# A change to a kernel

A Trainium2 kernel in raw Bass. Each change is traced through the code before it is run; then its result is given, and at the end why.

## The inputs

From the reference program:

~~~python
D_MODEL = 1024
BATCH = 1
SEQ = 512
DEPTH = 2
DEC_BATCH = 8
DEC_SEQ = 8
PAST_LEN = 4096
PAGE_SIZE = 128
N_A_LAYERS = DEPTH // 2
N_B_LAYERS = DEPTH - N_A_LAYERS
D_RNN = D_MODEL
RG_BLOCKS = 8
RG_BLOCK_W = D_RNN // RG_BLOCKS
CONV_W = 4
RG_C = 8.0
HEAD_DIM = 64
N_HEADS = D_MODEL // HEAD_DIM
N_KV_HEADS = 4
GROUP = N_HEADS // N_KV_HEADS
WINDOW = 128
ROPE_THETA = 10000.0
N_KEYS = 128
N_EXPERTS = N_KEYS * N_KEYS
PEER_HEADS = 8
PEER_TOPK = 16
D_KEY = 256
PEER_CHUNK = 128
EPS = 1e-6
kernel_name = 'yoco_rglru_swa_sink_peer_step'
_drawn_inputs = setup_inputs
def setup_inputs(seed: int = 0) -> dict:
    key = jax.random.key(seed)
    ks = jax.random.split(key, 32)
    f32 = jnp.float32
    def nrm(k, shape, scale):
        return jax.random.normal(k, shape, f32) * scale
    def gain(k, shape):
        return 1.0 + 0.02 * jax.random.normal(k, shape, f32)
    na, nb = N_A_LAYERS, N_B_LAYERS
    a0 = jax.random.uniform(ks[10], (na, D_RNN), f32, 0.9, 0.999)
    return {
        'x_prompt': nrm(ks[0], (BATCH, SEQ, D_MODEL), 1.0),
        'x_sample': nrm(ks[1], (DEC_BATCH, DEC_SEQ, D_MODEL), 1.0),
        'state_conv': nrm(ks[2], (na, DEC_BATCH, CONV_W - 1, D_RNN), 1.0),
        'state_h': nrm(ks[3], (na, DEC_BATCH, D_RNN), 0.5),
        'cache_k': nrm(ks[4], (DEC_BATCH, WINDOW, N_KV_HEADS, HEAD_DIM), 1.0),
        'cache_v': nrm(ks[5], (DEC_BATCH, WINDOW, N_KV_HEADS, HEAD_DIM), 1.0),
        'rg_norm': gain(ks[6], (na, D_MODEL)),
        'rg_w_in': nrm(ks[7], (na, D_MODEL, 2 * D_RNN), D_MODEL ** -0.5),
        'rg_conv_w': nrm(ks[8], (na, CONV_W, D_RNN), CONV_W ** -0.5),
        'rg_conv_b': nrm(ks[9], (na, D_RNN), 0.02),
        'rg_wa': nrm(ks[11], (na, RG_BLOCKS, RG_BLOCK_W, RG_BLOCK_W), RG_BLOCK_W ** -0.5),
        'rg_ba': nrm(ks[12], (na, D_RNN), 0.02),
        'rg_wx': nrm(ks[13], (na, RG_BLOCKS, RG_BLOCK_W, RG_BLOCK_W), RG_BLOCK_W ** -0.5),
        'rg_bx': nrm(ks[14], (na, D_RNN), 0.02),
        'rg_lambda': jnp.log(a0) - jnp.log1p(-a0),
        'rg_w_out': nrm(ks[15], (na, D_RNN, D_MODEL), D_RNN ** -0.5),
        'kv_norm': gain(ks[16], (D_MODEL,)),
        'w_kv': nrm(ks[17], (D_MODEL, 2 * N_KV_HEADS * HEAD_DIM), D_MODEL ** -0.5),
        'attn_norm': gain(ks[18], (nb, D_MODEL)),
        'w_q': nrm(ks[19], (nb, D_MODEL, N_HEADS * HEAD_DIM), D_MODEL ** -0.5),
        'sinks': nrm(ks[20], (nb, N_HEADS), 1.0),
        'w_o': nrm(ks[21], (nb, N_HEADS * HEAD_DIM, D_MODEL), (N_HEADS * HEAD_DIM) ** -0.5),
        'ffn_norm': gain(ks[22], (DEPTH, D_MODEL)),
        'peer_wq': nrm(ks[23], (DEPTH, D_MODEL, PEER_HEADS * D_KEY), D_MODEL ** -0.5),
        'peer_subkeys': nrm(ks[24], (DEPTH, 2, N_KEYS, D_KEY // 2), (D_KEY // 2) ** -0.5),
        'peer_u': nrm(ks[25], (DEPTH, N_EXPERTS, D_MODEL), D_MODEL ** -0.5),
        'peer_v': nrm(ks[26], (DEPTH, N_EXPERTS, D_MODEL), 0.1),
        'final_norm': gain(ks[27], (D_MODEL,)),
    }
def setup_inputs(seed=0):
    import zlib
    import numpy as np
    out = dict(_drawn_inputs(seed))
    spreads = {}
    factors = {'rg_ba': 8.0,
     'rg_bx': 7.859,
     'kv_norm': 2.856,
     'attn_norm': 8.0,
     'sinks': 12.006,
     'ffn_norm': 5.47,
     'final_norm': 9.624}
    for name, (base, spread) in spreads.items():
        noise = np.random.default_rng([zlib.crc32(name.encode()), seed]).standard_normal(out[name].shape)
        drawn = base * np.exp(spread * noise) if base else spread * noise
        out[name] = __import__('jax').numpy.asarray(drawn.astype(out[name].dtype))
    for name, factor in factors.items():
        out[name] = (out[name] * factor).astype(out[name].dtype)
    return out
~~~

## The kernel

This version passes the check below. Parts that the changes do not touch are left out, as marked.

~~~python
from contextlib import ExitStack
import concourse.bass as bass
from concourse import mybir
F32 = mybir.dt.float32
F32R = mybir.dt.float32r
U32 = mybir.dt.uint32
ALU = mybir.AluOpType
ACT = mybir.ActivationFunctionType
X = mybir.AxisListType.X
P = 128
D = 1024
NC = D // P
TP, NB, TS = 512, 8, 8
T = TP + NB * TS
# ... lines 15 to 18 left out
GRP = NH // NKV
WIN = 128
NQB = TP // WIN
PH, TOPK = 8, 16
KEYS = 128
DN = 384
ND = DN // P
GB = 32
NGB = DN // GB
NA = KEYS * DN // TP
SMP = NB * TS
S0 = SMP
S1 = P
ROWS = 8
GATH = 2 * (S0 + S1)
EPS = 1e-6
BIG = -3.0e38
C_ID, C_IOTA, C_FOLD = 0, P, 2 * P
C_COS = C_FOLD + SMP
# ... lines 38 to 48 left out
P_SINK = P_H0 + NC * NB
P_SKS = P_SINK + NH
P_SK = P_SKS + 1
P_N = P_SK + 4 * KEYS
# ... lines 53 to 57 left out
    if w in (W_A, W_X):
        return D_A + NC * (w - W_A + 1)
    return w + 1 + 2 * (NC - 1)
# ... lines 61 to 94 stand in the diff
def after(name, l, n):
    return PER_LAYER[name] * l + n
class Chain:
    def __init__(self, eng, sem):
        self.eng, self.sem, self.n = eng, sem, 0
    def did(self, ins):
        ins.then_inc(self.sem, 1)
        self.n += 1
    def settle(self):
        self.eng.wait_ge(self.sem, self.n)
class Span:
    def __init__(self, nc, at, end):
        self.nc, self.at, self.end = nc, at, end
    def take(self, name, shape, dt=F32):
        size = 4
        for n in shape[1:]:
            size *= n
        t = self.nc.alloc_sbuf_tensor_at(name, shape, dt, offset=self.at, align_bytes=32)
        self.at += -(-size // 32) * 32
        assert self.at <= self.end, (name, self.at, self.end)
        return t
SB_LO, SB_HI = 16512, 229344
def decoder(nc, xin, consts, params, wts, wv, stconv, kcT, kc, vc, uT, u, v,
            yT, convP, hOut, kNew, vNewP, vNewS, kKeep, vKeep, convS, gate_dram, s_dram):
    with ExitStack() as ctx:
        sems = {}
        def sem(name):
            if name not in sems:
                sems[name] = ctx.enter_context(nc.semaphore(name))
            return sems[name]
        ps = ctx.enter_context(nc.psum_tensor("ps", [P, 8, 512], F32))
# ... lines 126 to 128 left out
        prm = base.take("prm", [P, P_N])
# ... lines 130 to 142 left out
        ident = cst[:, C_ID:C_ID + P]
        iota = cst[:, C_IOTA:C_IOTA + P]
        fold = cst[:, C_FOLD:C_FOLD + SMP]
        st = Span(nc, x_at, xn_at)
        ig = st.take("ig", [P, NC, T])
        dec = st.take("dec", [P, NC, T])
        st = Span(nc, free_at, SB_HI)
# ... lines 150 to 157 left out
        st = Span(nc, x_at, xn_at)
# ... lines 159 to 161 left out
        st = Span(nc, free_at, SB_HI)
# ... lines 163 to 172 left out
        st = Span(nc, rot_at, wv_at)
        pss = st.take("pss", [P, NB, WIN + TS])
        pssT = st.take("pssT", [P, NB, P])
        st = Span(nc, wv_at, SB_HI)
# ... lines 177 to 180 left out
        st = Span(nc, free_at, SB_HI)
# ... lines 182 to 184 left out
        pgate = st.take("pgate", [P, S0 + S1])
        sring = st.take("sring", [P, 4, 2, DN])
        slotT = st.take("slotT", [P, 3, DN])
        slot = st.take("slot", [P, 2, 3, P])
        exs = st.take("exs", [P, 2, PH])
        top_at = st.at
        sv = st.take("sv", [P, 4, 2 * PH, TOPK])
        si = st.take("si", [P, 4, 2 * PH, TOPK], U32)
        svS = st.take("svS", [P, PH, TOPK])
        siS = st.take("siS", [P, PH, TOPK], U32)
        cv = st.take("cv", [P, PH, TOPK])
        ci = st.take("ci", [P, PH, TOPK], U32)
        cab = st.take("cab", [P, 2, PH, TOPK], U32)
        cabf = st.take("cabf", [P, 2, PH, TOPK])
        cand = st.take("cand", [P, PH, TOPK * TOPK])
        cand2 = st.take("cand2", [P, PH, TOPK * TOPK])
        gblk_at = st.at
        gblk = st.take("gblk", [P, 2, KEYS, GB])
        st = Span(nc, top_at, gblk_at)
        hotA = st.take("hotA", [P, HOTS, KEYS])
# ... lines 205 to 213 stand in the diff
        hl = st.take("hl", [P, 3, DN], F32R)
        more_at = st.at
        raw2 = st.take("raw2", [P, 4, NC, P])
        low2 = Span(nc, more_at, SB_HI).take("low2", [P, 4, NC, P], F32R)
        rowsA = Span(nc, xn_at, free_at).take("rowsA", [P, ROWS // 2, D])
        st = Span(nc, x_at, xn_at)
        ytok = st.take("ytok", [P, ND, D])
# ... lines 221 to 229 left out
        def halves(lo):
            return ps[:, lo:lo + 2, 0:H2]
        def two(ap):
            return ap.rearrange("p (h t) -> p h t", h=2)
        def sbank(u):
            return ps[:, 4 * (u % 2):4 * (u % 2) + 2, :]
        def dbank(d):
            return 2 * (d % 2)
        def wide(b):
            return ps[:, b:b + 2, :].rearrange("p b n -> p (b n)")
# ... lines 240 to 246 stand in the diff
        block = ctx.enter_context(nc.Block())
        @block.sync
        def _(spq):
            for h in range(2):
                spq.dma_start(xT[:, 4 * h:4 * h + 4], xin[:, 4 * h:4 * h + 4]).then_inc(sem(f"x_loaded{h}"), 16)
            spq.dma_start(prm[:, :], params).then_inc(sem("params_loaded"), 16)
            def load_weights(lo, hi):
                for w in range(lo, hi):
                    if w - 2 in (W_A, W_X):
                        spq.wait_ge(sem("tile_done"), tiles_made(w - 2))
                    elif w >= 2:
                        spq.wait_ge(sem("w_split"), splits_made(w - 2))
                    spq.dma_start(raw[:, w % 2], wts[w]).then_inc(sem(f"w_loaded{w % 2}"), 16)
            def experts(l):
                w_end, d_end = (W_K, W_N)[l], (D_K, D_N)[l]
                def load_gates(g):
                    spq.dma_start(gt[:, g % 2], gate_dram[l].rearrange("b p (g n) -> p b g n", n=GE * GB)[:, :, g]
# ... lines 264 to 307 left out
            spq.wait_ge(sem("d_free"), D_A)
            spq.dma_start(convP, xpre[:, :, TP:TP + CW - 1]).then_inc(sem("states_out"), 16)
# ... lines 310 to 323 left out
            spq.dma_start(kNew, kR[:, :, TP - WIN:T]).then_inc(sem("out_done"), 16)
# ... lines 325 to 337 left out
        def _(pool):
# ... lines 339 to 342 left out
            def split_weights(lo, hi):
                for w in range(lo, hi):
# ... lines 345 to 357 left out
                    if W_PQ0 <= w < W_K or w >= W_PQ1:
                        pool.wait_ge(sem("qh_ready"), w + 1 - (W_PQ0 if w < W_K else W_PQ1 - 2 * PH))
# ... lines 360 to 365 left out
                    pool.wait_ge(sem("wh_ready"), n + 1 - (2 * PH if w >= W_K else 0))
# ... lines 367 to 399 left out
        def _(act):
# ... lines 401 to 413 left out
            def high_weight(l, f):
# ... lines 415 to 417 left out
                act.activation(high[:, w % 2], raw[:, w % 2], ACT.Copy).then_inc(sem("qh_ready"), 1)
            def split_x(k):
                for c in range(NC):
                    act.wait_ge(sem("x_whole"), k * NC + c + 1)
                    act.activation(xh[:, c], xn[:, c], ACT.Copy).then_inc(sem("xh_ready"), 1)
            def rg_lru():
# ... lines 424 to 429 left out
                for f in range(NC):
                    act.wait_ge(sem("tile_done"), D_IN + f + 1)
                    act.activation(two(gate[:, f]), halves(dbank(f)), ACT.Gelu_apprx_tanh
                                   ).then_inc(sem("d_free"), 1)
                act.wait_ge(sem("pad_ready"), 1)
                act.wait_ge(sem("st_loaded"), 16)
                for f in range(NC):
# ... lines 437 to 442 left out
                    act.activation(xpreS[:, f, :, CW - 1:],
                                   ps[:, b + 1, TP - H2:H2].rearrange("p (b s) -> p b s", b=NB),
                                   ACT.Copy).then_inc(sem("d_free"), 1)
                for k, (d0, dst, bias) in enumerate(((D_A, rg, P_BA), (D_X, ig, P_BX))):
                    for f in range(NC):
                        act.wait_ge(sem("tile_done"), d0 + f + 1)
                        act.activation(two(dst[:, f]), halves(dbank(d0 + f)), ACT.Sigmoid,
                                       bias=prm[:, bias + f:bias + f + 1]).then_inc(sem("d_free"), 1)
                act.wait_ge(sem("d_free"), D_OUT)
# ... lines 452 to 462 left out
                split_x(X_OUT)
            def queries(l):
# ... lines 465 to 473 stand in the diff
                    if f + 2 < 2 * PH:
                        high_weight(l, f + 2)
                    else:
                        high_tile(l, f + 2 - 2 * PH)
                    if f >= 3:
                        act.wait_ge(sem("sc_done"), after("sc_done", l, f - 2))
                    act.activation(two(qT[:, f % 3]), halves(dbank(d0 + f)), ACT.Copy).then_inc(sem("d_free"), 1)
                    if f:
                        copy_scores(f - 1)
                high_tile(l, 2)
                copy_scores(2 * PH - 1)
            def high_tile(l, m):
                if m < KEYS:
                    act.wait_ge(sem(f"t_loaded{m % 4}"), 16 * (l * KEYS // 4 + m // 4 + 1))
                else:
                    act.wait_ge(sem(f"v_loaded{m % 8}"), 16 * (l * KEYS // 8 + (m - KEYS) // 8 + 1))
                if m >= 3:
                    act.wait_ge(sem("mm_done"), after("mm_done", l, m - 2))
                elif m:
                    act.wait_ge(sem("tile_done"), (D_K, D_N)[l] - 2 + m)
                act.activation(high[:, (m + 2) % 3], tile_raw(m), ACT.Copy).then_inc(sem("hi_ready"), 1)
            def hidden(l):
# ... lines 496 to 499 left out
                def copy_slots(t):
                    act.wait_ge(sem("turned"), after("turned", l, t + 1))
                    act.activation(slotT[:, :, t * P:(t + 1) * P],
                                   ps[:, TURN, 0:3 * P].rearrange("p (a t) -> p a t", a=3),
                                   ACT.Copy).then_inc(sem("slot_ready"), 1)
                def weigh_ones(g):
                    act.wait_ge(sem("ones_made"), after("ones_made", l, g + 1))
                    for i in range(4):
                        n, k = 4 * g + i, (4 * g + i) % HOTS
                        ins = act.activation(hotB[:, k], hotB[:, k], ACT.Copy, scale=slotT[:, 2, n:n + 1])
                    ins.then_inc(sem("hot"), 1)
                def copy_gates(g):
                    b = g * 4 // GB
                    if g * 4 % GB == 0 and b >= 2:
                        act.wait_ge(sem(f"g_stored{b % 2}"), after("g_stored", l, 16 * (b // 2)))
                    act.wait_ge(sem("g_done"), after("g_done", l, g + 1))
                    act.activation(gblk[:, b % 2, :, g * 4 % GB:g * 4 % GB + 4],
                                   ps[:, 2 + g % 2, :].rearrange("p (t k) -> p k t", t=4),
                                   ACT.Copy).then_inc(sem("g_copied"), 1)
                def store_gates(b):
                    act.wait_ge(sem("g_copied"), after("g_copied", l, (b + 1) * GB // 4))
# ... lines 521 to 523 left out
                for m in range(KEYS):
                    p = m // 2
                    act.wait_ge(sem("mm_done"), after("mm_done", l, m + 1))
                    if m % 2 == 0 and p >= 4:
# ... lines 528 to 556 stand in the diff
                    if n >= 3:
                        act.wait_ge(sem("mm_done"), after("mm_done", l, KEYS + n - 2))
                    act.activation(hh[:, n % 3], sring[:, n // 2 % 4, n % 2], ACT.Copy
# ... lines 560 to 562 left out
                for n in range(KEYS):
                    if n + 2 < KEYS:
                        high_hidden(n + 2)
                    if n + 3 < KEYS:
                        high_tile(l, KEYS + n + 3)
                    if n == PHID1_AT:
                        act.wait_ge(sem("row_used"), after("row_used", l, S0 + S1))
                        act.activation(phid[:, S0:], phid[:, S0:], ACT.Gelu).then_inc(sem("phid_ready"), 1)
                act.wait_ge(sem("mm_done"), after("mm_done", l, 2 * KEYS))
                for c in (0, 2):
                    act.activation(ytok[:, c], wide(YC[c]), ACT.Copy).then_inc(sem("y_copied"), 1)
# ... lines 574 to 584 left out
            def attention():
# ... lines 586 to 603 left out
                for u in range(NQB * NKV):
# ... lines 605 to 607 left out
                    act.activation(prT[:, u % 2].rearrange("p (b j) k -> p b (j k)", b=2), ps[:, 2:4, :],
                                   ACT.Copy).then_inc(sem("prT_ready"), 1)
# ... lines 610 to 616 left out
                act.activation(pssN[:, :, :].rearrange("p (b j) k -> p b (j k)", b=2), ps[0:TS, 6:8, :],
                               ACT.Copy).then_inc(sem("pssT_ready"), 1)
# ... lines 619 to 632 left out
        def _(dve):
            chain = Chain(dve, sem("dve_chain"))
# ... lines 635 to 659 left out
            def add_residual(d0):
                for f in range(NC):
                    dve.wait_ge(sem("tile_done"), d0 + f + 1)
                    dve.tensor_tensor(two(xT[:, f]), two(xT[:, f]), halves(dbank(d0 + f)), ALU.add
                                      ).then_inc(sem("d_free"), 1)
            def rg_lru():
# ... lines 666 to 684 left out
                for f in range(NC):
                    dve.wait_ge(sem("pre_copied"), f + 1)
                    dve.wait_ge(sem("d_free"), D_IN + NC + f + 1)
# ... lines 688 to 703 left out
                for f in range(NC):
                    dve.wait_ge(sem("d_free"), D_X + f + 1)
# ... lines 706 to 735 left out
                chain.did(dve.tensor_copy(hlast[:, :, 0:1], rg[:, :, TP - 1:TP]))
                dve.tensor_copy(hlast[:, :, 1:1 + NB],
                                rg[:, :, TP:T].rearrange("p c (b s) -> p c b s", b=NB)[:, :, :, TS - 1]
                                ).then_inc(sem("hlast_ready"), 1)
                add_residual(D_OUT)
                dve.wait_ge(sem("d_free"), D_PQ0)
# ... lines 742 to 748 stand in the diff
                chain.settle()
                for t in range(4):
                    chain.did(dve.max_index(si[:, t, j, 0:8], sv[:, t, j, 0:8], b[:, t]))
                    chain.did(dve.match_replace(sc2[:, t], sv[:, t, j, 0:8], b[:, t], BIG))
                chain.settle()
                for t in range(4):
                    ins = dve.max(sv[:, t, j, 8:16], sc2[:, t])
                    if t < 3:
                        chain.did(ins)
                ins.then_inc(sem("sc_read"), 1)
                chain.settle()
# ... lines 760 to 782 stand in the diff
                    nonlocal rows_done
                    for k in range(rows_done, min(rows_done + n, GATH)):
                        c = k % (S0 + S1)
                        row = row_slot(k)
                        if k == S0 + S1:
                            dve.wait_ge(sem("phid_ready"), after("phid_ready", l, 1))
                            chain.did(dve.tensor_tensor(phid[:, 0:S0], phid[:, 0:S0], pgate[:, 0:S0], ALU.mult))
                            chain.settle()
                        if k == S0 + S1 + S0:
                            dve.wait_ge(sem("phid_ready"), after("phid_ready", l, 2))
                            chain.did(dve.tensor_tensor(phid[:, S0:], phid[:, S0:], pgate[:, S0:], ALU.mult))
                            dve.wait_ge(sem("row_used"), after("row_used", l, k))
                            chain.did(dve.tensor_copy(accS0[:, :], wide(ACC)))
                            chain.settle()
                        dve.wait_ge(sem(f"row_loaded{k % ROWS}"), 16 * (GATH // ROWS * l + k // ROWS + 1))
                        if k < S0 + S1:
                            if k == 0:
                                dve.wait_ge(sem("xs_done"), after("xs_done", l, 1))
                            dve.scalar_tensor_tensor(row, row, 1.0, wide(XS0 if k < S0 else XS1), ALU.mult, ALU.mult,
                                                     accum_out=phid[:, c:c + 1]).then_inc(sem("row_used"), 1)
                        elif c in (0, S0):
                            dve.tensor_scalar(wide(ACC), row, phid[:, c:c + 1], None, ALU.mult
                                              ).then_inc(sem("row_used"), 1)
                        else:
                            dve.wait_ge(sem("row_used"), after("row_used", l, k))
                            dve.scalar_tensor_tensor(wide(ACC), row, phid[:, c:c + 1], wide(ACC), ALU.mult, ALU.add
                                                     ).then_inc(sem("row_used"), 1)
                    rows_done = min(rows_done + n, GATH)
                def by_head(ap):
                    return ap.rearrange("p (h k) -> p h k", k=TOPK)
                def best_pairs(svt, sit, nh, g, ex, ia, ib, free=None, between=None):
                    c, c2 = cand[:, 0:nh], cand2[:, 0:nh]
                    s4 = svt.rearrange("p (h a) k -> p h a k", a=2)
                    sif, sb = keyP[:, 0:2 * nh * TOPK], by_head(sbP[:, 0:nh * TOPK])
                    chain.did(dve.tensor_copy(sb, s4[:, :, 1]))
                    chain.did(dve.tensor_copy(by_head(sif), sit))
                    chain.settle()
                    chain.did(dve.tensor_tensor(
                        c.rearrange("p h (i j) -> p h i j", i=TOPK),
                        s4[:, :, 0].unsqueeze(3).broadcast_to([P, nh, TOPK, TOPK]),
                        sb.unsqueeze(2).broadcast_to([P, nh, TOPK, TOPK]), ALU.add))
                    chain.settle()
                    for h in range(nh):
                        chain.did(dve.max(cv[:, h, 0:8], c[:, h]))
                        if g and h % 4 == 3:
                            dots(1)
                    chain.settle()
                    for h in range(nh):
                        chain.did(dve.max_index(ci[:, h, 0:8], cv[:, h, 0:8], c[:, h]))
                        chain.did(dve.match_replace(c2[:, h], cv[:, h, 0:8], c[:, h], BIG))
                        if g and h % 2:
                            dots(1)
                    chain.settle()
                    for h in range(nh):
                        chain.did(dve.max(cv[:, h, 8:16], c2[:, h]))
                        if g and h % 4 == 3:
                            dots(1)
# ... lines 840 to 842 left out
                    if free:
                        dve.wait_ge(sem(free[0]), free[1])
                    dve.tensor_tensor(ex, cv[:, 0:nh], cv[:, 0:nh, 0:1].broadcast_to([P, nh, TOPK]),
# ... lines 846 to 852 stand in the diff
                    chain.did(dve.tensor_scalar(cab[:, 1, 0:nh], ci[:, 0:nh], TOPK - 1, None, ALU.bitwise_and))
                    chain.settle()
                    for a in range(2):
                        chain.did(dve.tensor_copy(cabf[:, a, 0:nh], cab[:, a, 0:nh]))
                    chain.settle()
                    f4 = sif.rearrange("p (h a k) -> p h a k", a=2, k=TOPK)
                    eq = [b_.rearrange("p h (k i) -> p h k i", k=TOPK) for b_ in (c, c2)]
                    for a in range(2):
                        chain.did(dve.tensor_tensor(
                            eq[a], cabf[:, a, 0:nh].unsqueeze(3).broadcast_to([P, nh, TOPK, TOPK]),
                            iotaP[:, 0:TOPK].unsqueeze(1).unsqueeze(1).broadcast_to([P, nh, TOPK, TOPK]),
                            ALU.is_equal))
                        dots(g)
                    chain.settle()
                    for a in range(2):
                        chain.did(dve.tensor_tensor(
                            eq[a], eq[a], f4[:, :, a].unsqueeze(2).broadcast_to([P, nh, TOPK, TOPK]),
                            ALU.mult))
                        dots(g)
                    chain.settle()
                    for a in range(2):
# ... lines 874 to 880 stand in the diff
                def normalise(n, nh, ex):
                    dve.wait_ge(sem("ex_out"), after("ex_out", l, n))
# ... lines 883 to 886 left out
                    return dve.tensor_tensor(ex, ex, exs[:, 1, 0:nh].unsqueeze(2).broadcast_to([P, nh, TOPK]),
                                             ALU.mult)
                def normalise_sparse():
                    chain.did(normalise(2, PH // 2, by_head(pgate[:, 0:S0])))
                    chain.did(normalise(2, PH, by_head(pgate[:, S0:])))
                def normalise_dense(t):
                    normalise(t + 3, PH, by_head(slot[:, t % 2, 2])).then_inc(sem("slots"), 1)
                def dense_pairs(t, between):
                    s = slot[:, t % 2]
                    best_pairs(sv[:, t], si[:, t], PH, 1, by_head(s[:, 2]), by_head(s[:, 0]), by_head(s[:, 1]),
                               ("turned", after("turned", l, t - 1)) if t >= 2 else None, between)
                def one_hots(t):
                    dve.wait_ge(sem("slot_ready"), after("slot_ready", l, t + 1))
                    for g in range(t * P // 4, (t + 1) * P // 4):
# ... lines 901 to 903 left out
                        for a, hot in enumerate((hotA, hotB)):
                            ins = dve.tensor_tensor(
# ... lines 906 to 912 stand in the diff
                    dve.wait_ge(sem(f"s_loaded{n // 2 % 4}"), 16 * (l * KEYS // 8 + n // 8 + 1))
                    dve.wait_ge(sem(f"gt_loaded{n // GE % 2}"), after("gt_loaded", l, 16 * (n // GE // 2 + 1)))
                    hb = sring[:, n // 2 % 4, n % 2].rearrange("p (b t) -> p b t", b=NGB)
                    dve.tensor_tensor(hb, hb, gt[:, n // GE % 2, :, n % GE * GB:(n % GE + 1) * GB], ALU.mult
# ... lines 917 to 922 left out
                    dve.wait_ge(sem("consts_loaded"), 16)
                def low_tile(m):
# ... lines 925 to 943 stand in the diff
                for t in range(ND):
                    one_hots(t)
                dots(DOTS_UP - 3 - rows_done)
                for n in range(3):
                    gate_hidden(n)
# ... lines 949 to 951 left out
                dots(DOTS_UP - rows_done)
                for n in range(KEYS):
                    if n + 3 < KEYS:
                        gate_hidden(n + 3)
                    dots(1)
# ... lines 957 to 959 left out
                    dots(n % 2)
                dots(GATH)
                dve.wait_ge(sem("mm_done"), after("mm_done", l, 2 * KEYS))
                dve.tensor_copy(ytok[:, 1], wide(YC[1])).then_inc(sem("y_copied"), 1)
                dve.wait_ge(sem("row_used"), after("row_used", l, GATH))
                dve.tensor_copy(accS1[:, :], wide(ACC)).then_inc(sem("a_copied"), 1)
# ... lines 966 to 974 left out
            def rope(d0, n, dst):
                for f in range(n):
# ... lines 977 to 980 left out
                    dve.tensor_tensor(two(rc[:, r]), halves(dbank(d)), two(atc[:, 0:T]), ALU.mult
                                      ).then_inc(sem("d_free"), 1)
                    chain.settle()
                    dve.wait_ge(sem("d_free"), d + 1)
# ... lines 985 to 987 left out
            def attention():
# ... lines 989 to 1004 left out
                def scale_max(u):
                    n, kv = divmod(u, NKV)
                    p, m = pr[:, u % 2], sm[:, u % 2]
                    lo = 0 if n else WIN
# ... lines 1009 to 1021 left out
                    sk = prm[:, P_SINK + kv * GRP:P_SINK + (kv + 1) * GRP]
# ... lines 1023 to 1102 left out
                dve.wait_ge(sem("d_free"), D_PQ1)
# ... lines 1104 to 1114 left out
        def _(pe):
# ... lines 1116 to 1124 left out
            def project_tile(w0, d0, f, k):
                i, w, d = f % 2, w0 + f, d0 + f
                pe.wait_ge(sem("w_split"), splits_made(w))
                if d >= 2:
                    pe.wait_ge(sem("d_free"), d - 1)
# ... lines 1130 to 1137 left out
            def project(w0, d0, n, k):
                for f in range(n):
                    project_tile(w0, d0, f, k)
            def rg_gates():
                for w, d0 in ((W_A, D_A), (W_X, D_X)):
                    pe.wait_ge(sem(f"w_loaded{w % 2}"), 16 * (w // 2 + 1))
                    for f in range(NC):
                        d = d0 + f
                        pe.wait_ge(sem("xc_ready"), f + 1)
                        pe.wait_ge(sem("d_free"), d - 1)
                        for h in range(2):
                            ins = pe.matmul(ps[:, dbank(d) + h, 0:H2], raw[:, w % 2, f],
                                            xc[:, f, h * H2:(h + 1) * H2], start=True, stop=True)
                        ins.then_inc(sem("tile_done"), 1)
            def experts(l):
                w0, d0 = (W_PQ0, W_PQ1)[l], (D_PQ0, D_PQ1)[l]
                def scores(j):
                    pe.wait_ge(sem("d_free"), d0 + j + 1)
                    if j >= 2:
                        pe.wait_ge(sem("sc_copied"), after("sc_copied", l, j - 1))
                    sk = prm[:, P_SK + (2 * l + j % 2) * KEYS:P_SK + (2 * l + j % 2 + 1) * KEYS]
# ... lines 1159 to 1166 stand in the diff
                    if m >= 2:
                        pe.wait_ge(sem("g_up"), after("g_up", l, m - 1))
                    a, b = high[:, (m + 2) % 3], low[:, m % 4]
                    for c in range(NC):
                        for k, (w, x) in enumerate(((a, xh), (a, xl), (b, xh))):
                            ins = pe.matmul(ps[:, m % 2, 0:DN], w[:, c], x[:, c, 0:DN],
                                            start=(c == 0 and k == 0), stop=(c == NC - 1 and k == 2))
                    ins.then_inc(sem("mm_done"), 1)
                def sparse_x():
                    for e in range(2):
                        for c in range(NC):
                            pe.matmul(ps[e * SMP:(e + 1) * SMP, XS0 + c // 4, (c % 4) * P:(c % 4 + 1) * P],
                                      xn[:, c, TP:T], ident, start=True, stop=True)
                    pe.wait_ge(sem("sc_copied"), after("sc_copied", l, 2 * PH))
                    for c in range(NC):
                        ins = pe.matmul(ps[:, XS1 + c // 4, (c % 4) * P:(c % 4 + 1) * P],
                                        xn[:, c, DN:TP], ident, start=True, stop=True)
                    ins.then_inc(sem("xs_done"), 1)
                def turn(t):
                    pe.wait_ge(sem("slots"), after("slots", l, t + 1))
                    if t:
                        pe.wait_ge(sem("slot_ready"), after("slot_ready", l, t))
                    for a in range(3):
                        ins = pe.transpose(ps[:, TURN, a * P:(a + 1) * P], slot[:, t % 2, a], ident)
                    ins.then_inc(sem("turned"), 1)
                def gates(g):
# ... lines 1193 to 1195 left out
                    else:
                        pe.wait_ge(sem("row_used"), after("row_used", l, S0))
# ... lines 1198 to 1202 left out
                def down(n):
# ... lines 1204 to 1208 left out
                    for c in (0, 2, 1):
                        if n == 0:
                            if c == 0:
                                pe.wait_ge(sem("g_copied"), after("g_copied", l, DN // 4))
                            elif c == 2:
                                pe.wait_ge(sem("g_up"), after("g_up", l, KEYS))
                            else:
                                pe.wait_ge(sem("row_used"), after("row_used", l, S0 + S1))
# ... lines 1217 to 1222 left out
                def residual():
                    pe.wait_ge(sem("y_copied"), after("y_copied", l, 3))
                    pe.wait_ge(sem("a_copied"), after("a_copied", l, 1))
                    for k in range(NC):
                        if k >= 4:
                            pe.wait_ge(sem("y_added"), after("y_added", l, k - 3))
                        for c in range(4):
                            src = ytok[:, c, k * P:(k + 1) * P] if c < ND else accS1[:, k * P:(k + 1) * P]
                            ins = pe.transpose(ps[:, (2, 3, 0, 1)[k % 4], c * P:(c + 1) * P], src, ident)
                        ins.then_inc(sem("y_turned"), 1)
                    for c in range(NC):
                        ins = pe.matmul(ps[:, ACC, c * SMP:(c + 1) * SMP], accS0[:, c * P:(c + 1) * P], fold,
                                        start=True, stop=True)
# ... lines 1236 to 1241 stand in the diff
                        scores(f - 1)
                up(0)
                scores(2 * PH - 1)
# ... lines 1245 to 1253 stand in the diff
                    for g in groups_of(m):
                        gates(g)
                for n in range(KEYS):
                    down(n)
                residual()
            def attention():
                project(W_K, D_K, 2, X_KV)
                pe.wait_ge(sem("wv_loaded"), 16)
                for t in range(TT):
                    m = min(P, T - t * P)
# ... lines 1264 to 1271 left out
                def scores(u):
                    n, kv = divmod(u, NKV)
                    ks = max(0, n - 1) * WIN
                    lo = 0 if n else WIN
                    if u >= 2:
                        pe.wait_ge(sem("pmax"), u - 1)
                    for g in range(GRP):
                        ins = pe.matmul(sbank(u)[:, g // 2, (g % 2) * 256 + lo:(g % 2 + 1) * 256],
                                        qR[:, kv * GRP + g, n * WIN:(n + 1) * WIN],
                                        kR[:, kv, ks:(n + 1) * WIN], start=True, stop=True)
                    ins.then_inc(sem("p_scores"), 1)
# ... lines 1283 to 1302 left out
                def sample_scores():
                    pe.wait_ge(sem("pmax"), U)
                    pe.wait_ge(sem("qS_ready"), 1)
                    pe.wait_ge(sem("kc_loaded"), 16)
                    pe.wait_ge(sem("vc_loaded"), 16)
                    pe.wait_ge(sem("vnew_loaded"), 16 * NB)
                    for b in range(NB):
                        for kv in range(NKV):
                            o = sbank(b // 4)[32 * kv:32 * kv + 32, b // 2 % 2, (b % 2) * 256:(b % 2) * 256 + WIN + TS]
                            q = qS[:, b, kv * GRP:(kv + 1) * GRP].rearrange("p g s -> p (g s)")
                            pe.matmul(o[:, 0:WIN], q, kc_sb[:, b, kv], start=True, stop=True)
                            ins = pe.matmul(o[:, WIN:], q, kR[:, kv, TP + b * TS:TP + (b + 1) * TS],
                                            start=True, stop=True)
                    ins.then_inc(sem("s_scores"), 1)
# ... lines 1317 to 1354 left out
def _shape_constants():
# ... lines 1356 to 1364 left out
    c[:, C_COS:C_COS + T] = np.tile(cos, (4, 1))
# ... lines 1366 to 1373 left out
    c[:, C_FOLD:C_FOLD + SMP] = np.tile(np.eye(SMP), (2, 1))
# ... lines 1375 to 1395 left out
        np.broadcast_to(sinks, (P, NH)), np.repeat(sinks, TS).reshape(P, 1), subkeys], axis=1)
# ... lines 1397 to 1437 left out
~~~

## The check

Each version is built for the chip and then run in the instruction-level simulator with its race detector on. The run must end, and the outputs must be finite and agree with the reference within bounds. A version can fail by a data race, a semaphore race, a deadlock, NaN or inf, wrong values, a read of memory that it has not written, or a refusal by the build. The simulator fills memory that was never written with NaN and refuses most reads of bytes that still belong to an earlier tile.

## Change 1, to the kernel above

~~~diff
--- before.py
+++ after.py
@@ -61,34 +61,31 @@
 def splits_made(w):
     return w + 1 if w < W_A else w - 1
 (X_IN, X_OUT, X_F0, X_KV, X_AT, X_O, X_F1) = range(7)
-EXP_S, EXP_T = 21, (29, 41, 54)
-TURN_T = (39, 51, 68)
-GROUP0, GROUPS_PER_TILE = 56, 2
+EXP_S, EXP_T = 8, (14, 26, 39)
+TURN_T = (27, 40, 50)
+GROUP0, GROUPS_PER_TILE = 43, 1.25
 HOTS = 24
 GE = 8
-IOTA_AT = 3
 PHID0_AT, PHID1_AT = 64, 4
 DOTS_UP = 193
 def groups_of(m):
-    lo = min(max(0, m - GROUP0) * GROUPS_PER_TILE, DN // 4)
-    hi = min(max(0, m + 1 - GROUP0) * GROUPS_PER_TILE, DN // 4)
+    lo = min(int(max(0, m - GROUP0) * GROUPS_PER_TILE), DN // 4)
+    hi = min(int(max(0, m + 1 - GROUP0) * GROUPS_PER_TILE), DN // 4)
     return range(lo, hi)
 def gathers_by(m):
-    if m < 7:
+    if m < 4:
         n = 0
-    elif m < 9:
-        n = 4 * (m - 6)
-    elif m < 58:
-        n = 8 + 1.24 * (m - 8)
-    elif m < 106:
-        n = 70 + 2 * (m - 58)
+    elif m < 6:
+        n = 4 * (m - 3)
+    elif m < GROUP0:
+        n = 8 + 1.3 * (m - 5)
     else:
-        n = 166 + 1.36 * (m - 106)
-    return min(int(n), GATH)
+        n = 57 + 1.75 * (m - GROUP0)
+    return min(int(n), DOTS_UP + 3)
 PER_LAYER = {
     "mm_done": 2 * KEYS, "hi_ready": 2 * KEYS, "lo_ready": KEYS, "vlo_ready": KEYS, "g_up": KEYS, "h_mul": KEYS, "h_split": KEYS,
     "hh_ready": KEYS, "row_used": GATH, "picked": 2, "xs_done": 1, "sc_done": 2 * PH, "sc_copied": 2 * PH,
-    "sc_read": 2 * PH, "scS_read": 1, "ex_in": 2 + ND, "ex_out": 2 + ND, "turned": ND, "slot_ready": ND, "slots": ND,
+    "sc_read": 2 * PH, "scS_read": PH // 2, "ex_in": PH + PH // 2 + ND, "ex_out": 2 + ND, "turned": ND, "slot_ready": ND, "slots": ND,
     "hot": DN // 4, "ones_made": DN // 4, "iota_ready": 1, "g_done": DN // 4, "g_copied": DN // 4, "g_stored": 16 * NGB // 2, "gt_loaded": 16 * KEYS // GE // 2,
     "phid_ready": 2, "y_copied": 3, "a_copied": 1, "y_turned": NC, "y_added": NC + 1,
 }
@@ -205,9 +202,9 @@
         hotB = st.take("hotB", [P, HOTS, KEYS])
         gt = Span(nc, top_at, gblk_at).take("gt", [P, 2, NGB, GE * GB])
         st = Span(nc, gblk_at, SB_HI)
-        sc = st.take("sc", [P, 3, 4, KEYS])
+        sc = st.take("sc", [P, 6, 4, KEYS])
         sc2 = st.take("sc2", [P, 4, KEYS])
-        scS2 = st.take("scS2", [P, PH, KEYS])
+        scS2 = st.take("scS2", [P, 2, KEYS])
         qT = st.take("qT", [P, 3, T])
         st = Span(nc, gblk_at, SB_HI)
         hh = st.take("hh", [P, 3, DN], F32R)
@@ -240,7 +237,7 @@
         v_tiles = v.rearrange("(l a b) d -> l a b d", l=2, b=KEYS)
         s_pairs = s_dram.rearrange("l a p n -> l (a p n)").rearrange("l (g p n) -> l g p n", p=P, n=2 * DN)
         XS0, XS1, YC = 2, 4, (2, 4, 0)
-        ACC, TURN, IOTA = 6, 6, 7
+        ACC, SCS, TURN, IOTA = 6, 6, 6, 7
         iotaP = ps[:, IOTA, 0:KEYS]
         keyP = ps[:, IOTA, KEYS:KEYS + 2 * PH * TOPK]
         sbP = ps[:, IOTA, KEYS + 2 * PH * TOPK:]
@@ -465,9 +462,9 @@
                 d0 = (D_PQ0, D_PQ1)[l]
                 def copy_scores(j):
                     act.wait_ge(sem("sc_done"), after("sc_done", l, j + 1))
-                    if j >= 3:
-                        act.wait_ge(sem("sc_read"), after("sc_read", l, j - 2))
-                    act.activation(sc[:, j % 3].rearrange("p t k -> p (t k)"), ps[:, 4 + j % 2, :], ACT.Copy
+                    if j >= 6:
+                        act.wait_ge(sem("sc_read"), after("sc_read", l, j - 5))
+                    act.activation(sc[:, j % 6].rearrange("p t k -> p (t k)"), ps[:, 4 + j % 2, :], ACT.Copy
                                    ).then_inc(sem("sc_copied"), 1)
                 for f in range(2 * PH):
                     act.wait_ge(sem("tile_done"), d0 + f + 1)
@@ -528,29 +525,29 @@
                         act.wait_ge(sem(f"s_stored{p % 4}"), 16 * (l * KEYS // 8 + p // 4))
                     act.activation(sring[:, p % 4, m % 2], ps[:, m % 2, 0:DN], ACT.Gelu
                                    ).then_inc(sem("g_up"), 1)
-                    high_tile(l, m + 3)
+                    for g in groups_of(m + 1):
+                        weigh_ones(g)
+                    for g in groups_of(m):
+                        copy_gates(g)
                     if m % 2:
                         store_pair(p)
                     if m == EXP_S:
-                        act.wait_ge(sem("ex_in"), after("ex_in", l, 2))
+                        act.wait_ge(sem("ex_in"), after("ex_in", l, PH + PH // 2))
                         act.activation(pgate[:, :], pgate[:, :], ACT.Exp).then_inc(sem("ex_out"), 2)
                     if m in EXP_T:
                         t = EXP_T.index(m)
-                        act.wait_ge(sem("ex_in"), after("ex_in", l, t + 3))
+                        act.wait_ge(sem("ex_in"), after("ex_in", l, PH + PH // 2 + t + 1))
                         act.activation(slot[:, t % 2, 2], slot[:, t % 2, 2], ACT.Exp).then_inc(sem("ex_out"), 1)
                     if m in TURN_T:
                         copy_slots(TURN_T.index(m))
                     if m == PHID0_AT:
                         act.wait_ge(sem("row_used"), after("row_used", l, S0))
                         act.activation(phid[:, 0:S0], phid[:, 0:S0], ACT.Gelu).then_inc(sem("phid_ready"), 1)
-                    done = groups_of(m).start // (GB // 4)
+                    high_tile(l, m + 3)
+                    done = groups_of(m + 1).start // (GB // 4)
                     while stored < done:
                         store_gates(stored)
                         stored += 1
-                    for g in groups_of(m + 1):
-                        weigh_ones(g)
-                    for g in groups_of(m):
-                        copy_gates(g)
             def output(l):
                 def high_hidden(n):
                     act.wait_ge(sem("h_mul"), after("h_mul", l, n + 1))
@@ -742,7 +739,7 @@
                 dve.wait_ge(sem("states_out"), 48)
                 dve.memset(mark[:, :], 0.0).then_inc(sem("x_ready"), 1)
             def stage1(l, j):
-                b = sc[:, j % 3]
+                b = sc[:, j % 6]
                 dve.wait_ge(sem("sc_copied"), after("sc_copied", l, j + 1))
                 for t in range(4):
                     chain.did(dve.max(sv[:, t, j, 0:8], b[:, t]))
@@ -760,23 +757,26 @@
                 dve.wait_ge(sem("sc_read"), after("sc_read", l, j + 1))
                 for t in range(4):
                     chain.did(dve.max_index(si[:, t, j, 8:16], sv[:, t, j, 8:16], sc2[:, t]))
-            def stage1_samples(l):
-                def scores(j):
-                    return ps[:, 6 + j // 4, (j % 4) * KEYS:(j % 4 + 1) * KEYS]
-                dve.wait_ge(sem("sc_done"), after("sc_done", l, 2 * PH))
-                for j in range(PH):
-                    chain.did(dve.max(svS[:, j, 0:8], scores(j)))
-                chain.settle()
-                for j in range(PH):
-                    chain.did(dve.max_index(siS[:, j, 0:8], svS[:, j, 0:8], scores(j)))
-                    chain.did(dve.match_replace(scS2[:, j], svS[:, j, 0:8], scores(j), BIG))
+            def stage1_samples(l, q):
+                def scores(a):
+                    c = q % 2 * 2 + a
+                    return ps[:, SCS, c * KEYS:(c + 1) * KEYS]
+                best, at = svS[:, 2 * q:2 * q + 2], siS[:, 2 * q:2 * q + 2]
+                dve.wait_ge(sem("sc_done"), after("sc_done", l, 4 * q + 4))
+                for a in range(2):
+                    chain.did(dve.max(best[:, a, 0:8], scores(a)))
+                chain.settle()
+                for a in range(2):
+                    chain.did(dve.max_index(at[:, a, 0:8], best[:, a, 0:8], scores(a)))
+                    chain.did(dve.match_replace(scS2[:, a], best[:, a, 0:8], scores(a), BIG))
                 chain.settle()
                 dve.memset(mark[:, :], 0.0).then_inc(sem("scS_read"), 1)
-                for j in range(PH):
-                    chain.did(dve.max(svS[:, j, 8:16], scS2[:, j]))
-                chain.settle()
-                for j in range(PH):
-                    chain.did(dve.max_index(siS[:, j, 8:16], svS[:, j, 8:16], scS2[:, j]))
+                for a in range(2):
+                    chain.did(dve.max(best[:, a, 8:16], scS2[:, a]))
+                chain.settle()
+                for a in range(2):
+                    chain.did(dve.max_index(at[:, a, 8:16], best[:, a, 8:16], scS2[:, a]))
+                chain.settle()
             def experts(l):
                 rows_done = 0
                 def dots(n):
@@ -846,7 +846,7 @@
                                       ALU.subtract).then_inc(sem("ex_in"), 1)
                     for h in range(nh):
                         chain.did(dve.max_index(ci[:, h, 8:16], cv[:, h, 8:16], c2[:, h]))
-                        if g and h % 4 == 3:
+                        if g and h % 2:
                             dots(1)
                     chain.settle()
                     chain.did(dve.tensor_scalar(cab[:, 0, 0:nh], ci[:, 0:nh], 4, None, ALU.logical_shift_right))
@@ -874,7 +874,7 @@
                         chain.did(dve.tensor_reduce((ia, ib)[a], eq[a], X, ALU.add))
                         dots(g)
                     chain.settle()
-                def take_rows(n, lo, ns, ia, ib):
+                def take_rows(lo, ns, ia, ib):
                     chain.did(dve.tensor_scalar(ia, ia, float(KEYS), float(l * KEYS * KEYS), ALU.mult, ALU.add))
                     chain.settle()
                     dve.tensor_tensor(pick[:, lo:lo + ns], ia, ib, ALU.add).then_inc(sem("picked"), 1)
@@ -906,7 +906,7 @@
                                 hot[:, k:k + 4], iotaP.unsqueeze(1).broadcast_to([P, 4, KEYS]),
                                 slotT[:, a, 4 * g:4 * g + 4].unsqueeze(2).broadcast_to([P, 4, KEYS]), ALU.is_equal)
                         ins.then_inc(sem("ones_made"), 1)
-                        dots(1)
+                        dots(2 if g % 5 < 2 else 1)
                         if g == 8:
                             normalise_dense(2)
                 def gate_hidden(n):
@@ -925,19 +925,27 @@
                     dve.wait_ge(sem("hi_ready"), after("hi_ready", l, m + 1))
                     dve.tensor_tensor(tile_low(m), tile_raw(m), high[:, (m + 2) % 3].bitcast(F32), ALU.subtract
                                       ).then_inc(sem("vlo_ready"), 1)
+                def sample_pairs(q):
+                    stage1_samples(l, q)
+                    cols = slice(q * TOPK, (q + 1) * TOPK)
+                    best_pairs(svS[:, 2 * q:2 * q + 2], siS[:, 2 * q:2 * q + 2], 1, 0, by_head(pgate[:, cols]),
+                               by_head(slot[:, 0, 0, cols]), by_head(slot[:, 0, 1, cols]))
+                def last_tile_pairs(h):
+                    cols = slice(h * TOPK, (h + 1) * TOPK)
+                    best_pairs(sv[:, 3, 2 * h:2 * h + 2], si[:, 3, 2 * h:2 * h + 2], 1, 0,
+                               by_head(pgate[:, S0 + h * TOPK:S0 + (h + 1) * TOPK]),
+                               by_head(slot[:, 1, 0, cols]), by_head(slot[:, 1, 1, cols]))
+                dve.wait_ge(sem("iota_ready"), after("iota_ready", l, 1))
                 for j in range(2 * PH):
                     stage1(l, j)
-                stage1_samples(l)
-                chain.settle()
-                dve.wait_ge(sem("iota_ready"), after("iota_ready", l, 1))
-                s = slot[:, 0]
-                ia, ib = s[:, 0, 0:S0], s[:, 1, 0:S0]
-                best_pairs(svS[:, :], siS[:, :], PH // 2, 0, by_head(pgate[:, 0:S0]), by_head(ia), by_head(ib))
-                take_rows(0, 0, S0, ia, ib)
-                s = slot[:, 1]
-                ia, ib = s[:, 0], s[:, 1]
-                best_pairs(sv[:, 3], si[:, 3], PH, 1, by_head(pgate[:, S0:]), by_head(ia), by_head(ib))
-                take_rows(1, S0, S1, ia, ib)
+                    if j % 2:
+                        chain.settle()
+                        last_tile_pairs(j // 2)
+                    if j % 4 == 0 and j:
+                        sample_pairs(j // 4 - 1)
+                sample_pairs(PH // 2 - 1)
+                take_rows(0, S0, slot[:, 0, 0, 0:S0], slot[:, 0, 1, 0:S0])
+                take_rows(S0, S1, slot[:, 1, 0], slot[:, 1, 1])
                 dense_pairs(0, normalise_sparse)
                 dense_pairs(1, lambda: normalise_dense(0))
                 dense_pairs(2, lambda: normalise_dense(1))
@@ -1159,8 +1167,10 @@
                     for t in range(4):
                         pe.matmul(ps[:, 4 + j % 2, t * KEYS:(t + 1) * KEYS], qT[:, j % 3, t * P:(t + 1) * P], sk,
                                   start=True, stop=True)
-                    e, c = j // PH, j % PH
-                    pe.matmul(ps[e * SMP:(e + 1) * SMP, 6 + c // 4, (c % 4) * KEYS:(c % 4 + 1) * KEYS],
+                    q, e, c = j // 4, j // 2 % 2, j // 4 % 2 * 2 + j % 2
+                    if q >= 2 and j % 4 == 0:
+                        pe.wait_ge(sem("scS_read"), after("scS_read", l, q - 1))
+                    pe.matmul(ps[e * SMP:(e + 1) * SMP, SCS, c * KEYS:(c + 1) * KEYS],
                               qT[:, j % 3, TP:T], sk, start=True, stop=True).then_inc(sem("sc_done"), 1)
                 def up(m):
                     pe.wait_ge(sem("lo_ready"), after("lo_ready", l, m + 1))
@@ -1236,6 +1246,7 @@
                     ins.then_inc(sem("fold_done"), 1)
                 if l == 0:
                     pe.wait_ge(sem("consts_loaded"), 16)
+                pe.matmul(iotaP, ident, iota, start=True, stop=True).then_inc(sem("iota_ready"), 1)
                 for f in range(2 * PH):
                     project_tile(w0, d0, f, (X_F0, X_F1)[l])
                     if f:
@@ -1245,9 +1256,6 @@
                 up(1)
                 sparse_x()
                 for m in range(2, KEYS):
-                    if m == IOTA_AT:
-                        pe.wait_ge(sem("scS_read"), after("scS_read", l, 1))
-                        pe.matmul(iotaP, ident, iota, start=True, stop=True).then_inc(sem("iota_ready"), 1)
                     up(m)
                     if m in TURN_T:
                         turn(TURN_T.index(m))
~~~

### Trace

1. Hunks in order.
 - Constants: exponentials at tiles 8 and (14, 26, 39); turns at (27, 40, 50); `GROUP0` 43 with 1.25 groups per tile; new `gathers_by`.
 - `PER_LAYER`: `scS_read` 4, `ex_in` 15.
 - PSUM: `SCS` names bank 6.
 - ACT: `copy_scores` uses ring 6; in `hidden`, `weigh_ones` and `copy_gates` move before the exponentials, and `high_tile(l, m + 3)` moves after them.
 - DVE: `stage1_samples` is cut into four parts; one more site in `best_pairs` calls `dots` at every odd head; `one_hots` calls `dots(2 if g % 5 < 2 else 1)`; last-tile pairs are spread over stage 1 without dots.
 - PE: sample scores go to bank 6 with a wait on `scS_read`; the iota matmul moves to the layer start.

2. Semaphore totals. `ex_in` gets 8 from `last_tile_pairs`, 4 from `sample_pairs` and 3 dense: 15. `scS_read` gets 4, `picked` gets 2, `ex_out` 2 + 3. All agree with the table.

3. SBUF space. `sc` grows by 3*4*128*4 = 6144 bytes and `scS2` shrinks by 6*128*4 = 3072, a net 3072. The full total hangs on lines left out, and the growth is small.

4. Score ring. `copy_scores(6)` waits for `sc_read` 1, and DVE raises it after its last read of slot 0, in `stage1(0)`. For j=15 it waits for 10, which is slot 9 % 6 = 3 and 15 % 6 = 3. This closes.

5. Sample scores. For j=0..3, q=0, e is 0,0,1,1 and c is 0,1,0,1: heads 0,1 on partitions 0-63 and heads 2,3 on 64-127. `sample_pairs(0)` fills `pgate` columns 0:16 for both halves. At q=2, `scores(8)` reuses c=0 and waits for `scS_read` 1; at q=3, for 2. The bytes are protected.
 Is the bank? DVE reads c=0,1 of bank 6 in `sample_pairs(0)`, after `stage1(4)`. PE `scores(5)` to `scores(7)` write bank 6 and wait only on `sc_copied` and `d_free`. The Trainium skill states that a TensorE write and a VectorE read of one bank and quadrant collide even at disjoint columns, if they overlap in time. Nothing orders these. DVE spends many instructions per j, so PE probably has finished j=7 and stands at the `scS_read` wait of j=8. This remains a possible conflict.

6. Iota and bank 7. `pe.wait_ge(sem("consts_loaded"), 16)` precedes the first matmul, and DVE waits for `iota_ready` before any `best_pairs`. Sample scores no longer use bank 7. Earlier readers of bank 7 before each layer stand partly in lines left out.

7. Dots before the one-hots. One dense `best_pairs` with nh=8, g=1 calls 2 (h%4==3), 4 (h%2), 2 (h%4==3), 4 (new h%2), then 2+2+2. That is 18. Three tiles give 54. `last_tile_pairs` and `sample_pairs` pass g=0, hence none. The old version had four calls of 16, or 64 rows, before the one-hots.

8. Does `dots` reach row 192 while iota is still needed, since `wide(ACC)` covers bank 7? In `one_hots` 96 groups give 96 + 39 = 135; 54 + 135 = 189, below 192. The later `dots(DOTS_UP - 3 - rows_done)` gives 190. No overwrite.

9. Group schedule. m=43 gives group 0, m=44 group 1, m=45 group 2, m=46 groups 3 and 4, m=119 group 95. All 96 are covered once.
 ACT m=42 runs `weigh_ones(0)`, needing `ones_made` 1, after 54 dots. `gathers_by(41)` = 8 + 46.8 → 54, so rows are there.

10. Exponentials and turns. `EXP_S` at 8 needs `ex_in` 12, made with no dots. `slots` 1 needs 18 + 8 = 26 rows, and `gathers_by(19)` is 26, before turn 27. `slots` 2 needs 44, reached at m=33, before 40. `EXP_T[2]` at 39 also needs 44. These close.

11. PE `gates(0)` at m=43. Its branch ends `else: pe.wait_ge(sem("row_used"), after("row_used", l, S0))`, which protects `XS0` in banks 2 and 3 from the gate output `ps[:, 2 + g % 2]`. S0 = 64. The condition is left out, but the first groups into those banks are the ones that need it.
 Can DVE reach 64 rows first? After 54, groups 0..5 call 2,2,1,1,1,2 = 9 dots, so `row_used` is 63. Group 6 refills hot slot 0 (24 slots, four per group), which `gates(0)` reads, so it must wait for `g_done` 1. That wait lies in lines left out, but correct slot reuse demands it. `g_done` 1 comes from `gates(0)`, which waits for 64. The sum stops one short.

12. A second route to the same stop. ACT m=43 now runs `copy_gates(0)`, which waits for `g_done` 1 before `high_tile(l, 46)`. The last tile made high is 45. Pool splits tile 46 only after that, so gathers stay near `gathers_by(45)` = 60 or `gathers_by(46)` = 62. Row index 63 needs 64 gathers, first allowed at m=47 (57 + 7). Formerly `high_tile` came before this wait, and 64 rows were used before the first one-hot. Pool's exact placement is left out, but both routes point the same way.

13. Weighing. The wait of step 11 is a cycle by counts on any timing: PE needs row 64, DVE needs `gates(0)`, and ACT and Pool stand behind it. The shared bank of step 5 comes earlier in the program but depends on overlap. A stop at tile 43 of layer 0 is the forecast, with the bank conflict as runner-up.

Verdict before the run: it deadlocks (chance of passing: 10 in 100).

### Result

The version failed with a data race.

~~~text
PsumBankConflict: PSUM bank conflict (core 0): DVE READ(ps) and the earlier PE WRITE(ps) both use PSUM bank 6, partitions 0-31, and nothing orders them: the earlier instruction is PE instruction #1559 and engine DVE is only synchronized with PE instructions through #1506.
Prior Instruction I-20083 :  PE Matmult out=[dt.float32@ps_set+3456:[[4096, 64], [1, 128]]] in=[dt.float32@prm_51_set+321:[[705, 128], [1, 128]], dt.float32@qT_113_set+1664:[[1728, 128], [1, 64]]] start_tensor_calc=True stop_tensor_calc=True tile_size=(128, 64) tile_position=(0, 0)  update:S[sc_done]++1
Current Instruction I-11499 : DVE Max wait:S[sc_done]>=4 out=[dt.float32@svS_98_set:[[128, 128], [1, 8]]] in=[dt.float32@ps_set+3072:[[4096, 128], [1, 128]]]  update:S[dve_chain]++1
~~~

## Trying a fix

Step 5 found it. The PE write at `ps` offset 3456 is column block 3 of bank 6, from `scores(5)`; the DVE Max reads block 0 after `sc_done` 4. A repair must alternate filling and reading of the whole bank, with `sample_pairs` moved ahead of the next quarter.

~~~diff
--- before.py
+++ after.py
@@ -942,7 +942,6 @@
                         chain.settle()
                         last_tile_pairs(j // 2)
-                    if j % 4 == 0 and j:
-                        sample_pairs(j // 4 - 1)
-                sample_pairs(PH // 2 - 1)
+                    if j % 4 == 3:
+                        sample_pairs(j // 4)
                 take_rows(0, S0, slot[:, 0, 0, 0:S0], slot[:, 0, 1, 0:S0])
                 take_rows(S0, S1, slot[:, 1, 0], slot[:, 1, 1])
@@ -1169,6 +1168,6 @@
                                   start=True, stop=True)
                     q, e, c = j // 4, j // 2 % 2, j // 4 % 2 * 2 + j % 2
-                    if q >= 2 and j % 4 == 0:
-                        pe.wait_ge(sem("scS_read"), after("scS_read", l, q - 1))
+                    if q and j % 4 == 0:
+                        pe.wait_ge(sem("scS_read"), after("scS_read", l, q))
                     pe.matmul(ps[e * SMP:(e + 1) * SMP, SCS, c * KEYS:(c + 1) * KEYS],
                               qT[:, j % 3, TP:T], sk, start=True, stop=True).then_inc(sem("sc_done"), 1)
~~~

PE now starts a quarter only after DVE has read the previous one, and DVE reads a quarter only after its fourth score. `sample_pairs(q)` needs nothing from `scores(4 * q + 4)`, so the new wait closes no cycle, and `scS_read` and `ex_in` keep their totals. The larger risk was hidden by the race: by steps 11 and 12 `row_used` may stop at 63 or lower while `gates(0)` wants 64. A deadlock there is more likely than a pass. Chance of passing: 27 in 100.

The patched version deadlocked.

~~~text
DeadlockException: Deadlock detected!
simulate(): machine quiescent with 35 timeline(s) still parked — deadlock:
  core 0 I-12502: parked on SemWait { wait: SyncWait { sync_type: semaphore, id: 165, ant_name: Some("row_loaded4"), wait_mode: sem_ge_imm, wait_value: Some(128), wait_reg: None }, receive_overhead_ns: 7 }
  core 0 I-12503: parked on DeviceAcquire { device: Engine { engine: DVE, component: WAIT_STAGE }, role: OTHER, parts: DeviceParts { mask: 65535, mode: 0 } }
  core 0 I-12504: parked on DeviceAcquire { device: Engine { engine: DVE, component: WAIT_STAGE }, role: OTHER, parts: DeviceParts { mask: 65535, mode: 0 } }
  core 0 I-12506: parked on DeviceAcquire { device: Engine { engine: DVE, component: WAIT_STAGE }, role: OTHER, parts: DeviceParts { mask: 65535, mode: 0 } }
[cut]
~~~

### A second try, on top of the first

The first fault is gone, and a deadlock that it hid now shows. DVE is parked on `row_loaded4` for 128 = 16*(60 // 8 + 1), which is row index 60; the rest of the list is cut. `gathers_by(45)` is 57 + 3.5, so 60. ACT at m=43 waits in `copy_gates(0)` ahead of `high_tile(l, 46)`, `gates(0)` likely waits for 64 used rows, and Pool, without tile 46, stops at 60 gathers: step 12's route. Gathers alone are not enough. The dense pairs and groups 0 to 5 call 54 + 9 = 63 dots, and group 6 likely waits for `g_done`: step 11. A repair can supply 64 gathers by tile 45 and one more dot before group 6. Both schedules are printed, and the order on ACT can stay.

~~~diff
--- before.py
+++ after.py
@@ -81,5 +81,5 @@
         n = 8 + 1.3 * (m - 5)
     else:
-        n = 57 + 1.75 * (m - GROUP0)
+        n = 62 + 1.75 * (m - GROUP0)
     return min(int(n), DOTS_UP + 3)
 PER_LAYER = {
@@ -907,5 +907,5 @@
                                 slotT[:, a, 4 * g:4 * g + 4].unsqueeze(2).broadcast_to([P, 4, KEYS]), ALU.is_equal)
                         ins.then_inc(sem("ones_made"), 1)
-                        dots(2 if g % 5 < 2 else 1)
+                        dots(2 if g % 5 < 2 or g == 2 else 1)
                         if g == 8:
                             normalise_dense(2)
~~~

`gathers_by(45)` becomes 65, and groups 0 to 5 call 10 dots, so `row_used` reaches 64 and `gates(0)` can run. The one-hots end at 54 + 136 = 190 rows, equal to `DOTS_UP - 3` and below 192, so `wide(ACC)` does not touch the iota. Gathers now run five rows ahead of the old line; with eight row slots the dots still seem to stay near enough. Remaining risk is a left-out wait or a later bank conflict. Chance of passing: 70 in 100.

The patched version passed the check.

The run confirms that both faults are gone in the simulator; the patched version was not run on a chip. It cures the bank conflict: filling and reading of bank 6 now alternate. It gives up the overlap of a quarter's sample scores, and of the PE work queued behind them, with DVE's reads of the previous quarter. The "must alternate" of the first try is too strict: any order between each PE write and the DVE reads, or a different bank for them, would meet the rule. The two schedule hunks were run only together, so the extra dot, which rests on guessed waits, is not proven necessary.

## Why change 1 failed

Accesses by two engines to one PSUM bank and quadrant need an order even at disjoint columns. The PSUM page of the Trainium skill says that such an overlap of a TensorE write and a VectorE read raises an error and mostly spoils the read. Before change 1, DVE waited for `sc_done` 16 before reading, and the iota matmul waited for `scS_read`.

The second fault's rule: what an engine waits for must be reachable without the work queued behind that wait. Formerly `high_tile(l, m + 3)` stood before `copy_gates`, and the four `best_pairs` calls with dots used 64 rows before the first one-hot.

The trace in hindsight. Step 5 found the exact pair, then weakened it with "PE probably has finished j=7 and stands at the `scS_read` wait of j=8". That assumed timing; no printed wait makes DVE wait for `scores(5)` to `scores(7)` before the reads of `sample_pairs(0)`. Step 13 then ranked it below the stop because it "depends on overlap". The check asks whether anything orders the pair. For q=0, `dve.wait_ge(sem("sc_done"), after("sc_done", l, 4 * q + 4))` reaches only `scores(3)`, the `sc_copied` wait of `stage1(4)` reaches only `scores(4)`, and the message confirms that `scores(5)` is not ordered. The pair also comes in stage 1, long before tile 43. Step 5 is also wrong to call scores 0 to 3 the heads 0 to 3: `sk` is chosen by `j % 2`, so they are the two sides of heads 0 and 1. That does not touch the outcome.

Once the race was cured, the forecast deadlock did show. DVE stopped at row index 60, which fits `gathers_by(45)` = 60 and so the route of step 12. The 63 dots of step 11 recount correctly, but the run stopped short of them, and the hot-slot wait and the `gates` condition are not printed. For that route "a cycle by counts on any timing" in step 13 rests on those unprinted lines. Pool's gather lines are not printed either and the list of parked instructions is cut, so the link from tile 46 to row 60 is inferred. The patched version supplies 65 gathers by tile 45 and 64 dots by group 5.

To carry over. When one batch of PSUM reads is split so that it runs among the matmuls that fill the same bank, check that each write by another engine to that bank and quadrant, even at other columns, is ordered either before or after the reads. Rank an unordered pair by its missing wait and its place in the program, not by a guess at which engine is ahead.
